# A change to a kernel

A Trainium2 kernel in raw Bass. Each change is traced through the code before it is run; then its result is given, and at the end why.

## The inputs

From the reference program:

~~~python
D_MODEL = 1024
BATCH = 1
SEQ = 1024
DEPTH = 1
HEAD_DIM = 64
SWA_Q_HEADS = 8
SWA_KV_HEADS = 2
SWA_GROUP = SWA_Q_HEADS // SWA_KV_HEADS
WINDOW = 128
BLOCK = 128
FOX_HEADS = 8
SWA_WIDTH = SWA_Q_HEADS * HEAD_DIM
SWA_KV_WIDTH = SWA_KV_HEADS * HEAD_DIM
FOX_WIDTH = FOX_HEADS * HEAD_DIM
NUM_BUCKETS = 32
MAX_DISTANCE = 128
PEER_HEADS = 8
N_KEYS = 128
N_EXPERTS = N_KEYS * N_KEYS
PEER_TOPK = 16
PEER_QDIM = 128
PEER_HALF = PEER_QDIM // 2
PEER_CHUNK = 128
N_MOD = 6
EPS = 1e-6
NEG = -1e30
IN_SPLITS = (SWA_WIDTH, SWA_KV_WIDTH, SWA_KV_WIDTH, FOX_WIDTH, FOX_WIDTH, FOX_WIDTH, FOX_HEADS, D_MODEL, D_MODEL)
IN_WIDTH = sum(IN_SPLITS)
IN_OFFSETS = tuple(int(o) for o in np.cumsum(IN_SPLITS)[:-1])
kernel_name = "gated_swa_fox_peer_hybrid"
_drawn_inputs = setup_inputs
def setup_inputs(seed: int = 0) -> dict:
    key = jax.random.key(seed)
    ks = jax.random.split(key, 20)
    f32 = jnp.float32
    nrm = lambda k, shape, s: jax.random.normal(k, shape, f32) * s
    return {
        "x": nrm(ks[0], (BATCH, SEQ, D_MODEL), 1.0),
        "c": nrm(ks[1], (BATCH, D_MODEL), 1.0),
        "norm_mix_g": 1.0 + nrm(ks[2], (DEPTH, D_MODEL), 0.02),
        "norm_ffn_g": 1.0 + nrm(ks[3], (DEPTH, D_MODEL), 0.02),
        "w_ada": nrm(ks[4], (DEPTH, D_MODEL, N_MOD * D_MODEL), 0.5 * D_MODEL ** -0.5),
        "b_ada": nrm(ks[5], (DEPTH, N_MOD * D_MODEL), 0.02),
        "w_in": nrm(ks[6], (DEPTH, D_MODEL, IN_WIDTH), D_MODEL ** -0.5),
        "b_forget": 2.0 + nrm(ks[7], (DEPTH, FOX_HEADS), 0.5),
        "sinks": nrm(ks[8], (DEPTH, SWA_Q_HEADS), 0.5),
        "w_branch_a": nrm(ks[9], (DEPTH, SWA_WIDTH, D_MODEL), SWA_WIDTH ** -0.5),
        "w_branch_b": nrm(ks[10], (DEPTH, FOX_WIDTH, D_MODEL), FOX_WIDTH ** -0.5),
        "w_out": nrm(ks[11], (DEPTH, D_MODEL, D_MODEL), D_MODEL ** -0.5),
        "rel_bias": nrm(ks[12], (NUM_BUCKETS, SWA_Q_HEADS), 0.5),
        "w_query": nrm(ks[13], (DEPTH, D_MODEL, PEER_HEADS * PEER_QDIM), D_MODEL ** -0.5),
        "sub_keys": nrm(ks[14], (DEPTH, PEER_HEADS, 2, N_KEYS, PEER_HALF), PEER_HALF ** -0.5),
        "expert_down": nrm(ks[15], (DEPTH, N_EXPERTS, D_MODEL), D_MODEL ** -0.5),
        "expert_up": nrm(ks[16], (DEPTH, N_EXPERTS, D_MODEL), 0.3),
        "final_norm_g": 1.0 + nrm(ks[17], (D_MODEL,), 0.02),
    }
def setup_inputs(seed=0):
    import zlib
    import numpy as np
    out = dict(_drawn_inputs(seed))
    spreads = {}
    factors = {'norm_mix_g': 8.0,
     'norm_ffn_g': 7.541,
     'b_ada': 4.055,
     'b_forget': 2.716,
     'sinks': 104.297,
     'rel_bias': 3.675,
     'final_norm_g': 22.616}
    for name, (base, spread) in spreads.items():
        noise = np.random.default_rng([zlib.crc32(name.encode()), seed]).standard_normal(out[name].shape)
        drawn = base * np.exp(spread * noise) if base else spread * noise
        out[name] = __import__('jax').numpy.asarray(drawn.astype(out[name].dtype))
    for name, factor in factors.items():
        out[name] = (out[name] * factor).astype(out[name].dtype)
    return out
~~~

## The kernel

This version passes the check below. Parts that the changes do not touch are left out, as marked.

~~~python
from contextlib import ExitStack
import numpy as np
import concourse.bass as bass
from concourse import mybir
F32 = mybir.dt.float32
F32R = mybir.dt.float32r
U32 = mybir.dt.uint32
BF16 = mybir.dt.bfloat16
ALU = mybir.AluOpType
ACT = mybir.ActivationFunctionType
AX = mybir.AxisListType
P = 128
D = 1024
KT = D // P
S = 1024
TT = S // P
HALF = 512
NH = S // HALF
HD = 64
# ... lines 20 to 26 left out
LINE = 384
# ... lines 28 to 32 left out
EPS = 1e-6
# ... lines 34 to 53 left out
class Memory:
    def __init__(self, nc, ctx):
        self.nc, self.ctx = nc, ctx
        self.psum = ctx.enter_context(nc.psum_tensor("psum", [P, 8, HALF], F32))
        self.count = 0
    def at(self, name, shape, kb, dt=F32):
        return self.nc.alloc_sbuf_tensor_at(name, shape, dt, offset=SBUF_BASE + int(kb * 1024))
    def sem(self, name):
        return self.nc.alloc_semaphore(name)
    def stage(self, fn, *args):
        with self.nc.cleanup_on_exit():
            fn(self.nc, self, *args)
# ... lines 66 to 77 left out
def constants(nc, m, t):
    zeroed = m.sem("const_zeroed")
    made = m.sem("const_made")
    with nc.Block() as block:
        @block.gpsimd
        def _(pool):
            nc.gpsimd.memset(t.ident[:], 0.0).then_inc(zeroed, 1)
            nc.gpsimd.memset(t.mask[:], 0.0).then_inc(zeroed, 1)
            nc.gpsimd.memset(t.ones[:], 1.0).then_inc(zeroed, 1)
            pool.wait_ge(zeroed, 3)
            nc.gpsimd.affine_select(out=t.ident[:], in_=t.ident[:], compare_op=ALU.not_equal, fill=1.0, base=0,
                                    pattern=[[-1, P]], channel_multiplier=1).then_inc(made, 1)
            nc.gpsimd.affine_select(out=t.mask[:], in_=t.mask[:], compare_op=ALU.is_ge, fill=NEG, base=0,
                                    pattern=[[-1, P]], channel_multiplier=1).then_inc(made, 1)
# ... lines 92 to 117 stand in the diff
            for src, n in ((a.c, 1), (a.b_ada, 6), (a.norm_mix_g, 1), (a.norm_ffn_g, 1)):
# ... lines 119 to 249 stand in the diff
        nc.tensor.matmul(out, l_hi(k), r_lo(k), start=False, stop=False)
        mm = nc.tensor.matmul(out, l_lo(k), r_hi(k), start=False, stop=k == steps - 1)
    return mm
def projections(nc, m, t, a):
    raw = m.at("pw_raw", [P, 2, KT, P], 156)
    w_hi = m.at("pw_hi", [P, 2, KT, P], 164, F32R)
    w_lo = m.at("pw_lo", [P, 2, KT, P], 172, F32R)
    adaw = m.at("p_adaw", [P, 2, D], 180)
    acc = [t.gate1, m.at("p_acc_shift", [P, D], 188), m.at("p_acc_scale", [P, D], 192), t.gate2]
    sg = m.at("p_sigmoid", [P, 2, D], 196)
    tmp = m.at("p_adatmp", [P, 896], 204)
    fl = m.at("p_fl", [FOX_HEADS, D], 188)
    fe = m.at("p_fe", [FOX_HEADS, D], 192)
    bfl = t.bfl
    landed = [m.sem(f"p_w_landed{i}") for i in range(2)]
    hi = m.sem("p_hi")
    lo = m.sem("p_lo")
    done = m.sem("p_done")
    out = m.sem("p_out")
    stored = [m.sem(f"p_stored{i}") for i in range(2)]
    ada_landed = [m.sem(f"p_ada_landed{i}") for i in range(2)]
    weighed = m.sem("p_weighed")
    added = m.sem("p_added")
    summed = m.sem("p_summed")
    taken = m.sem("p_taken")
    small = m.sem("p_small")
# ... lines 276 to 281 left out
    with nc.Block() as block:
        @block.sync
        def _(sp):
            w_q = a.w_in[0, :, 0:NQ * P].rearrange("(k p) (c n) -> c p k n", p=P, n=P)
            w_g = a.w_in[0, :, GATE_COL:GATE_COL + NG * P].rearrange("(k p) (c n) -> c p k n", p=P, n=P)
            def load_q(g, u):
                if isinstance(g, int):
                    pass
                else:
                    sp.wait_ge(lo, g - 1)
                sp.dma_start(raw[:, u], w_q[g]).then_inc(landed[u], 16)
# ... lines 293 to 438 left out
def values(nc, m, t, a):
# ... lines 440 to 443 left out
    small = m.sem("v_small")
    turned = m.sem("v_turned")
# ... lines 446 to 451 left out
    with nc.Block() as block:
        @block.sync
        def _(sp):
# ... lines 455 to 466 left out
            for h in range(FOX_HEADS):
                src = bass.AP(t.line_dram.tensor, h * P * LINE + P - 1, [[LINE - 1, P], [1, 2 * P]])
# ... lines 469 to 471 left out
        def _(pe):
            pe.wait_ge(small, 48)
            nc.tensor.matmul(m.psum[0:FOX_HEADS, 7, 0:LINE], rel[:], pick[:], start=True, stop=True) \
                .then_inc(lined, 1)
            for n, c in enumerate(vchunks):
                for q in range(2):
                    u = 2 * n + q
                    if u >= 4:
                        pe.wait_ge(copied, u - 3)
                    for i in range(4):
                        mm = nc.tensor.transpose(m.psum[:, u % 4, i * P:(i + 1) * P],
                                                 t.qkvT[:, c, (4 * q + i) * P:(4 * q + i + 1) * P], t.ident[:])
                    mm.then_inc(turned, 1)
        @block.vector
        def _(dve):
            dve.wait_ge(lined, 1)
            dve.wait_ge(small, 48)
            nc.vector.tensor_tensor(line[:], m.psum[0:FOX_HEADS, 7, 0:LINE], outside[:], ALU.add) \
                .then_inc(linec, 1)
            for n in range(len(vchunks)):
                for q in range(2):
                    u = 2 * n + q
                    dve.wait_ge(turned, u + 1)
                    nc.vector.tensor_copy(t.v[:, 4 * q:4 * q + 4, n * P:(n + 1) * P],
                                          m.psum[:, u % 4].rearrange("p (i c) -> p i c", c=P)).then_inc(copied, 1)
            dve.wait_ge(bands, 16 * (5 + FOX_HEADS))
            nc.vector.tensor_scalar(t.negsink[:], t.negsink[:], -1.0, None, ALU.mult).then_inc(copied, 1)
def hold(eng, t):
    eng.sem_inc(t.passed, 1)
def attention(nc, m, t):
    JOBS = [(br, par, n) for br in (0, 1) for par in (0, 1) for n in range(TT)]
    NJ = len(JOBS)
# ... lines 504 to 531 left out
    turned = m.sem("at_turned")
# ... lines 533 to 536 left out
    inv = m.sem("at_inverted")
    normed = m.sem("at_normed")
# ... lines 539 to 542 left out
    before = [sum(len(g) for g in groups[:j]) for j in range(NJ + 1)]
# ... lines 544 to 546 left out
    def after(eng, sem, count):
        at_least(eng, sem, count + 1)
# ... lines 549 to 565 left out
        for stage, ahead in stages:
# ... lines 567 to 570 left out
    with nc.Block() as block:
        @block.sync
        def _(sp):
            def load(i, par):
                h = i * 2 + par
                row = t.negf_dram[h:h + 1, :] if isinstance(h, int) else t.negf_dram[bass.ds(h, 1), :]
                sp.dma_start(nf[:, par], row.partition_broadcast(P)).then_inc(negf_in[par], 16)
            sp.dma_start(t.negf_dram, t.negF[:]).then_inc(negf_out, 16)
            sp.wait_ge(negf_out, 16)
            for par in range(2):
                load(0, par)
            with sp.Fori(0, PAIRS - 1) as i:
                for par in range(2):
                    after(sp, maxed, i * NJ + (par + 1) * TT)
                    load(i + 1, par)
# ... lines 586 to 602 left out
        def _(pe):
            for sem in (scored, turned, weighted):
                pe.sem_inc(sem, 1)
            def score(i, j):
                br, par, n = JOBS[j]
                rows = slice(par * HD, (par + 1) * HD)
# ... lines 609 to 617 left out
                for h in range(0, w, HALF):
# ... lines 619 to 623 left out
                    if diag:
                        mm = nc.tensor.matmul(flat[:, o + x - P:o + x], t.ident[:], t.mask[:],
                                              start=False, stop=True)
                mm.then_inc(scored, 1)
            def turn(i, j):
                pe.wait_ge(expd, i * NJ + (j + 1))
                k0 = keys(JOBS[j])[0]
                for x, grp in enumerate(groups[j]):
                    G = before[j] + x
                    after(pe, copied_v if G % 2 else copied_a, i * NC + G // 2)
                    for y, kt in enumerate(grp):
                        o = (4 + G % 2) * HALF + y * P
                        mm = nc.tensor.transpose(flat[:, o:o + P], scs[j % 4][:, (kt - k0) * P:(kt - k0 + 1) * P],
                                                 t.ident[:])
                    mm.then_inc(turned, 1)
            def weigh(i, j):
                br, par, n = JOBS[j]
# ... lines 641 to 647 stand in the diff
                    mm = nc.tensor.matmul(m.psum[:, 6 + j % 2, 0:HD], pT[:, j % 2, y * P:(y + 1) * P],
                                          t.v[:, kt, bass.ds(col, HD)], start=y == 0, stop=y == len(ks) - 1)
                mm.then_inc(weighted, 1)
            def pair(i, last):
                for j in range(NJ):
                    run(i, last, j, (score, AHEAD_S), (turn, 1), (weigh, 0))
            for j in range(AHEAD_S):
                score(0, j)
            turn(0, 0)
            pairs(pe, pair)
        @block.scalar
        def _(act):
            act.sem_inc(copied_a, 1)
            def exp(i, j):
                br, par, n = JOBS[j]
                w = len(keys(JOBS[j])) * P
                act.wait_ge(negated, i * NJ + (j + 1))
                nc.scalar.activation(scs[j % 4][:, 0:w], scs[j % 4][:, 0:w], ACT.Exp,
                                     bias=nm[:, j:j + 1], accum_out=rs[:, j:j + 1]).then_inc(expd, 1)
                if br == 1:
                    nc.scalar.activation(se[:, j:j + 1], t.negsink[:, bass.ds(i * 2 + par, 1)], ACT.Exp,
                                         bias=nm[:, j:j + 1], scale=-1.0).then_inc(sunk, 1)
            def copy(i, j):
                copies(act, lambda o, x: nc.scalar.activation(o, x, ACT.Copy), 0, copied_a, i, j)
            def pair(i, last):
                for j in range(NJ):
                    run(i, last, j, (exp, AHEAD_S), (copy, 1))
                    if j == 0:
                        after(act, scored, i * NJ)
                        hold(act, t)
                        nc.scalar.activation(q_st[:, 1], t.qkvT[:, i], ACT.Copy, scale=SCALE).then_inc(q_win, 1)
# ... lines 679 to 683 left out
            nc.scalar.activation(q_st[:, 0], t.qkvT[:, 6], ACT.Copy, scale=SCALE).then_inc(q_fox, 1)
# ... lines 685 to 689 left out
        def _(dve):
            for sem in (maxed, copied_v, normed):
# ... lines 692 to 739 left out
def mixing(nc, m, t, a):
    KB = 4
    oT_hi = m.at("mx_oT_hi", [P, 2 * KB, S], 52, F32R)
    oT_lo = m.at("mx_oT_lo", [P, 2 * KB, S], 84, F32R)
    raw = m.at("mx_raw", [P, 2, 2 * KB, P], 180)
    w_hi = m.at("mx_w_hi", [P, 2, 2 * KB, P], 188, F32R)
    w_lo = m.at("mx_w_lo", [P, 2, 2 * KB, P], 196, F32R)
    gate = m.at("mx_gate", [P, 2, 2, S], 20)
    part = m.at("mx_part", [P, 2, S], 36)
    mix = m.at("mx_sum", [P, 2, S], 44)
    landed = [m.sem(f"mx_w_landed{i}") for i in range(2)]
    gated = [m.sem(f"mx_gate_landed{i}") for i in range(2)]
    turned = m.sem("mx_turned")
    o_hi = m.sem("mx_o_hi")
    o_lo = m.sem("mx_o_lo")
    hi = m.sem("mx_hi")
    lo = m.sem("mx_lo")
    done = m.sem("mx_done")
    scaled = m.sem("mx_scaled")
    summed = m.sem("mx_summed")
    m_hi = m.sem("mx_m_hi")
    m_lo = m.sem("mx_m_lo")
    UNITS = 2 * KB * NH
    with nc.Block() as block:
# ... lines 764 to 805 left out
        def _(act):
# ... lines 807 to 816 left out
            def step(g, u, last=False):
# ... lines 818 to 831 left out
        def _(dve):
            for x in range(UNITS):
# ... lines 834 to 836 left out
                nc.vector.tensor_tensor(oT_lo[:, c, cols], m.psum[:, x % 8], oT_hi[:, c, cols].bitcast(F32),
                                        ALU.subtract).then_inc(o_lo, 1)
            def step(g, u):
                dve.wait_ge(done, g + 1)
                dve.wait_ge(gated[u], (g - u) * 16 + 32)
                for br in range(2):
                    if not (isinstance(g, int) and g == 0):
                        dve.wait_ge(summed, g)
                    b = 4 * u + 2 * br
                    nc.vector.tensor_tensor(part[:, br], m.psum[:, b:b + 2].rearrange("p b n -> p (b n)"),
                                            gate[:, u, br], ALU.mult).then_inc(scaled, 1)
                dve.wait_ge(scaled, g * 2 + 2)
                if not (isinstance(g, int) and g < 2):
                    dve.wait_ge(m_lo, g - 1)
                nc.vector.tensor_tensor(mix[:, u], part[:, 0], part[:, 1], ALU.add).then_inc(summed, 1)
            peeled(dve, 0, KT, 2, step)
        @block.gpsimd
        def _(pool):
            def rest(g, u):
                pool.wait_ge(hi, g + 1)
                nc.gpsimd.tensor_tensor(w_lo[:, u], raw[:, u], w_hi[:, u].bitcast(F32), ALU.subtract) \
                    .then_inc(lo, 1)
            def step(g, u, last=False):
# ... lines 860 to 862 left out
                hold(pool, t)
                nc.gpsimd.tensor_tensor(t.mixT_lo[:, g], mix[:, u], t.mixT_hi[:, g].bitcast(F32), ALU.subtract) \
                    .then_inc(m_lo, 1)
            rest(0, 0)
# ... lines 867 to 943 stand in the diff
    if count > 2 * unroll:
        with eng.Fori(1, count // unroll - 1) as i:
            for u in range(unroll):
                body(i * unroll + (first + u), u)
    for u in range(unroll):
        body(first + count - unroll + u, u)
def at_least(eng, sem, value):
    if not (isinstance(value, int) and value <= 0):
        eng.wait_ge(sem, value)
class Ahead:
    def __init__(self, nc, m, t, a, name, first, count):
        self.nc, self.m, self.t, self.a = nc, m, t, a
        self.first, self.count = first, count
        self.full = m.at(name + "downT", [P, D], 168)
        self.raw = m.at(name + "down", [P, 2, D], 172)
        self.hi = m.at(name + "downT_hi", [P, 2, KT, P], 180, F32R)
        self.lo = [m.at(name + "downT_lo0", [P, KT, P], 188, F32R), m.at(name + "downT_lo1", [P, KT, P], 15, F32R)]
        self.out = m.at(name + "gelu", [P, 2, S], 7)
        self.landed = [m.sem(f"{name}down_landed{i}") for i in range(2)]
        self.turned = m.sem(name + "turned")
# ... lines 964 to 966 left out
        self.stored = [m.sem(f"{name}gelu_stored{i}") for i in range(2)]
    def load(self, sp, n, u):
        at_least(sp, self.turned, n - 1)
        e = n + self.first
        rows = slice(e * P, (e + 1) * P) if isinstance(e, int) else bass.ds(e * P, P)
        sp.dma_start(self.raw[:, u], self.a.expert_down[0, rows, :]).then_inc(self.landed[u], 16)
    def store(self, sp, n, u):
# ... lines 974 to 976 left out
        sp.dma_start(dst, self.out[:, u]).then_inc(self.stored[u], 16)
    def turn(self, pe, n, u):
        pe.wait_ge(self.landed[u], (n - u) * 8 + 16)
        at_least(pe, self.lo_done, n)
        for k in range(KT):
            mm = self.nc.tensor.transpose(self.m.psum[:, 2 + k // 4, (k % 4) * P:(k % 4 + 1) * P],
                                          self.raw[:, u, k * P:(k + 1) * P], self.t.ident[:])
        mm.then_inc(self.turned, 1)
    def split(self, act, n, u):
        act.wait_ge(self.turned, n + 1)
        at_least(act, self.lo_done, n)
        turned = self.m.psum[:, 2:4].rearrange("p b n -> p (b n)")
# ... lines 989 to 997 left out
    def product(self, out, u, h, k):
        cols = slice(h * HALF, (h + 1) * HALF)
        mm = self.nc.tensor.matmul
        mm(out, self.hi[:, u, k], self.t.hT_hi[:, k, cols], start=k == 0, stop=False)
        mm(out, self.hi[:, u, k], self.t.hT_lo[:, k, cols], start=False, stop=False)
        return mm(out, self.lo[u][:, k], self.t.hT_hi[:, k, cols], start=False, stop=k == KT - 1)
# ... lines 1004 to 1015 left out
def routing(nc, m, t, a):
    ah = Ahead(nc, m, t, a, "ra_", 0, AHEAD_ROUTING)
    raw = m.at("r_raw", [P, 2, KT, P], 84)
    w_hi = m.at("r_hi", [P, 2, KT, P], 92, F32R)
    w_lo = m.at("r_lo", [P, 2, KT, P], 100, F32R)
# ... lines 1021 to 1039 left out
    landed = [m.sem(f"r_w_landed{i}") for i in range(2)]
# ... lines 1041 to 1044 left out
    hi = m.sem("r_hi_done")
    lo = m.sem("r_lo_done")
# ... lines 1047 to 1050 left out
    x1 = m.sem("r_first_places")
# ... lines 1052 to 1072 left out
    UNITS = 6
# ... lines 1074 to 1078 left out
    with nc.Block() as block:
        @block.sync
        def _(sp):
            sp.dma_start(knat[:], a.sub_keys[0].rearrange("h s k d -> k (h s) d")).then_inc(keysl, 16)
            w_q = a.w_query[0].rearrange("(k p) (c n) -> c p k n", p=P, n=P)
            def load_w(g, u):
                at_least(sp, lo, g - 1)
                sp.dma_start(raw[:, u], w_q[g]).then_inc(landed[u], 16)
# ... lines 1087 to 1374 left out
    turned = m.sem("g_turned")
    copied = m.sem("g_copied")
    hi = m.sem("g_hi_done")
    lo = m.sem("g_lo_done")
# ... lines 1379 to 1382 left out
    done = m.sem("g_done")
    out_s = m.sem("g_out")
    a_done = m.sem("g_ahead_done")
    stored = t.table_stored
# ... lines 1387 to 1512 left out
def experts(nc, m, t, a):
    acc = t.acc
# ... lines 1515 to 1527 left out
    turned = m.sem("e_turned")
# ... lines 1529 to 1533 left out
    w_hi = m.sem("e_w_hi_done")
    w_lo = m.sem("e_w_lo_done")
# ... lines 1536 to 1549 left out
    with nc.Block() as block:
# ... lines 1551 to 1589 left out
            def turn(g, u):
                pe.wait_ge(l_land[u], (g - u) * 8 + 16)
                for k in range(KT):
                    mm = nc.tensor.transpose(m.psum[:, 2 + k // 4, (k % 4) * P:(k % 4 + 1) * P],
                                             left[:, u, k * P:(k + 1) * P], t.ident[:])
                mm.then_inc(turned, 1)
# ... lines 1596 to 1650 left out
        def _(dve):
# ... lines 1652 to 1668 left out
            def step(g, q, ahead):
# ... lines 1670 to 1688 left out
        def _(pool):
            def step(g, q, ahead):
                pool.wait_ge(w_hi, g + 1)
                nc.gpsimd.tensor_tensor(W_lo[:, q], Gc[:, q % 2], W_hi[:, q].bitcast(F32), ALU.subtract) \
                    .then_inc(w_lo, 1)
                pool.wait_ge(u_hi, g + 1)
                nc.gpsimd.tensor_tensor(U_lo[:, q], Uraw[:, q % 2], U_hi[:, q].bitcast(F32), ALU.subtract) \
                    .then_inc(u_lo, 1)
            both(pool, step)
def final(nc, m, t, a, out):
    xin = m.at("f_x", [P, 4, D], 20)
    prod = m.at("f_prod", [P, 2, D], 36)
    junk = m.at("f_junk", [P, 2, D], 44)
    res = m.at("f_out", [P, 2, D], 52)
    gf = m.at("f_gain", [P, D], 60)
    ssq = m.at("f_ssq", [P, TT], 64)
    mean = m.at("f_mean", [P, TT], 64.25)
    std = m.at("f_std", [P, TT], 64.5)
    rstd = m.at("f_rstd", [P, TT], 64.75)
    landed = [m.sem(f"f_landed{i}") for i in range(4)]
    gl = m.sem("f_gain_landed")
    gated = m.sem("f_gated")
    added = m.sem("f_added")
    squared = m.sem("f_squared")
    meand = m.sem("f_meaned")
    root = m.sem("f_root")
    inv = m.sem("f_inv")
    ready = m.sem("f_ready")
    stored = [m.sem(f"f_stored{i}") for i in range(2)]
    with nc.Block() as block:
        @block.sync
        def _(sp):
            sp.dma_start(gf[:], a.final_norm_g.rearrange("(o d) -> o d", o=1).partition_broadcast(P)) \
                .then_inc(gl, 16)
            for i in range(TT):
                if i >= 4:
                    sp.wait_ge(added, i - 3)
                sp.dma_start(xin[:, i % 4], t.x1[i * P:(i + 1) * P, :]).then_inc(landed[i % 4], 16)
            for i in range(TT):
                sp.wait_ge(ready, i + 1)
                sp.dma_start(out[0, i * P:(i + 1) * P, :], res[:, i % 2]).then_inc(stored[i % 2], 16)
            for s in range(2):
                sp.wait_ge(stored[s], 16 * TT // 2)
        @block.scalar
        def _(act):
            for i in range(TT):
                act.wait_ge(added, i + 1)
                if i >= 2:
                    act.wait_ge(squared, i - 1)
                nc.scalar.activation(junk[:, i % 2], t.acc[:, i], ACT.Square, accum_out=ssq[:, i:i + 1]) \
                    .then_inc(squared, 1)
            act.wait_ge(meand, 1)
            nc.scalar.activation(std[:], mean[:], ACT.Sqrt).then_inc(root, 1)
# ... lines 1742 to 1761 left out
class Arrays:
    def __init__(self, args, line_const):
# ... lines 1764 to 1767 left out
        self.w_ada = args["w_ada"]
# ... lines 1769 to 1774 left out
        self.w_out = args["w_out"]
# ... lines 1776 to 1784 left out
def build(nc, args, line_const, out):
    a = Arrays(args, line_const)
    with ExitStack() as ctx:
# ... lines 1788 to 1791 left out
        t.ident = m.at("ident", [P, P], 0)
# ... lines 1793 to 1795 left out
        t.cols = m.at("cols", [P, 9 * KT], 2)
        t.ccol = t.cols[:, 0:KT]
        t.bcol = t.cols[:, KT:7 * KT]
        t.gcol = t.cols[:, 7 * KT:9 * KT].rearrange("p (n k) -> p n k", k=KT)
        t.cact = m.at("cact", [P, KT], 2.3125)
        t.shift = m.at("shift", [P, 2, KT], 2.5)
        t.gain = m.at("gain", [P, 2, KT], 2.625)
# ... lines 1803 to 1805 left out
        t.gate1 = m.at("gate1", [P, D], 7)
        t.negF = m.at("negF", [FOX_HEADS, S], 15)
        t.hT_hi = m.at("hT_hi", [P, KT, S], 20, F32R)
        t.hT_lo = m.at("hT_lo", [P, KT, S], 52, F32R)
# ... lines 1810 to 1813 left out
        t.o = m.at("o", [P, 2, TT, HALF], 20)
        t.mixT_hi = m.at("mixT_hi", [P, KT, S], 116, F32R)
        t.mixT_lo = m.at("mixT_lo", [P, KT, S], 148, F32R)
        t.route = m.at("route", [P, 3, TT, P], 192)
        t.acc = m.at("acc", [P, TT, D], 84)
        t.gates = m.dram("gates", [2 * KT, P, S])
        t.line_dram = m.dram("bias_line", [FOX_HEADS, P, LINE])
        t.negf_dram = m.dram("negf_rows", [FOX_HEADS, S])
        t.x1 = m.dram("x1", [S, D])
# ... lines 1823 to 1836 stand in the diff
        m.stage(final, t, a, out)
_INS = ["x", "c", "norm_mix_g", "norm_ffn_g", "w_ada", "b_ada", "w_in", "b_forget", "sinks", "w_branch_a",
        "w_branch_b", "w_out", "rel_bias", "w_query", "sub_keys", "expert_down", "expert_up", "final_norm_g"]
def kernel(**inputs):
# ... lines 1841 to 1846 left out
    for name in _INS:
        arr = _np.ascontiguousarray(inputs[name])
        arrays[f"in_{name}"] = arr
        args[name] = nc.dram_tensor(f"in_{name}", arr.shape, _mybir.dt.from_np(arr.dtype),
# ... lines 1851 to 1858 left out
~~~

## The check

Each version is built for the chip and then run in the instruction-level simulator with its race detector on. The run must end, and the outputs must be finite and agree with the reference within bounds. A version can fail by a data race, a semaphore race, a deadlock, NaN or inf, wrong values, a read of memory that it has not written, or a refusal by the build. The simulator fills memory that was never written with NaN and refuses most reads of bytes that still belong to an earlier tile.

## Change 1, to the kernel above

~~~diff
--- before.py
+++ after.py
@@ -92,26 +92,104 @@
             nc.gpsimd.iota(t.iota[:], pattern=[[1, P]], base=0, channel_multiplier=0,
                            allow_small_or_imprecise_dtypes=True).then_inc(made, 1)
             pool.wait_ge(made, 3)
-def modulation(nc, m, t, a):
-    w = m.at("mod_w", [P, 2, KT, D], 84)
-    acc = m.at("mod_acc", [P, 2, D], 148)
-    sig = m.at("mod_sig", [P, KT], 156)
-    small = m.sem("mod_small_landed")
-    landed = [m.sem(f"mod_w_landed{i}") for i in range(2)]
-    act = m.sem("mod_sigmoid")
-    silu = m.sem("mod_silu")
-    step = m.sem("mod_acc_step")
-    summed = m.sem("mod_summed")
-    cols = m.sem("mod_cols")
-    rows = m.at("mod_rows", [9 * KT, P], 157)
-    turned = m.sem("mod_turned")
-    columns = m.sem("mod_columns")
+class NormEnd:
+    UNITS = NH * KT
+    FULL = 4
+    GRP = TT // NH
+    def __init__(self, nc, m, t, name, which, rows, scaled, banks, kb):
+        self.nc, self.m, self.t, self.which = nc, m, t, which
+        self.rows, self.scaled, self.banks = rows, scaled, banks
+        self.full = m.at(name + "full", [P, self.FULL, HALF], kb)
+        self.turned = m.sem(name + "turned")
+        self.affine = m.sem(name + "affine")
+        self.hi = m.sem(name + "hi")
+        self.lo_pool = m.sem(name + "lo_pool")
+        self.lo_dve = m.sem(name + "lo_dve")
+    def turn(self, pe, u):
+        g, k = divmod(u, KT)
+        if k == 0:
+            pe.wait_ge(self.scaled, self.GRP * (g + 1))
+        if u >= self.banks:
+            pe.wait_ge(self.affine, u - self.banks + 1)
+        for i in range(self.GRP):
+            mm = self.nc.tensor.transpose(self.m.psum[:, u % self.banks, i * P:(i + 1) * P],
+                                          self.rows[:, self.GRP * g + i, k * P:(k + 1) * P], self.t.ident[:])
+        mm.then_inc(self.turned, 1)
+    def lo(self, eng, engine, sem, u):
+        g, k = divmod(u, KT)
+        cols = slice(g * HALF, (g + 1) * HALF)
+        eng.wait_ge(self.hi, u + 1)
+        engine.tensor_tensor(self.t.hT_lo[:, k, cols], self.full[:, u % self.FULL],
+                             self.t.hT_hi[:, k, cols].bitcast(F32), ALU.subtract).then_inc(sem, 1)
+    def vector(self, dve):
+        nc, t = self.nc, self.t
+        for u in range(self.UNITS + 1):
+            if u < self.UNITS:
+                k = u % KT
+                dve.wait_ge(self.turned, u + 1)
+                if u >= self.FULL:
+                    dve.wait_ge(self.lo_dve if u % 2 else self.lo_pool, (u - self.FULL) // 2 + 1)
+                nc.vector.tensor_scalar(self.full[:, u % self.FULL], self.m.psum[:, u % self.banks],
+                                        t.gain[:, self.which, k:k + 1], t.shift[:, self.which, k:k + 1],
+                                        ALU.mult, ALU.add).then_inc(self.affine, 1)
+            if u % 2 == 0 and u:
+                self.lo(dve, nc.vector, self.lo_dve, u - 1)
+    def scalar(self, act):
+        for u in range(self.UNITS):
+            g, k = divmod(u, KT)
+            act.wait_ge(self.affine, u + 1)
+            self.nc.scalar.activation(self.t.hT_hi[:, k, g * HALF:(g + 1) * HALF], self.full[:, u % self.FULL],
+                                      ACT.Copy).then_inc(self.hi, 1)
+    def pool(self, pool):
+        for u in range(0, self.UNITS, 2):
+            self.lo(pool, self.nc.gpsimd, self.lo_pool, u)
+def first_norm(nc, m, t, a):
+    SLOTS = 4
+    BANKS = 6
+    x = m.at("fn_x", [P, TT, D], 84)
+    w = m.at("fn_w", [P, SLOTS, 2 * D], 116)
+    acc = m.at("fn_acc", [P, 2, D], 148)
+    sig = m.at("fn_sig", [P, KT], 156)
+    junk = m.at("fn_junk", [P, 2, D], 158)
+    ssq = m.at("fn_ssq", [P, TT], 166)
+    std = m.at("fn_std", [P, TT], 166.25)
+    rstd = m.at("fn_rstd", [P, TT], 166.5)
+    rows = m.at("fn_rows", [9 * KT, P], 167)
+    x_landed = [m.sem(f"fn_x_landed{i}") for i in range(TT)]
+    w_landed = [m.sem(f"fn_w_landed{i}") for i in range(SLOTS)]
+    small = m.sem("fn_small_landed")
+    act_sig = m.sem("fn_sigmoid")
+    silu = m.sem("fn_silu")
+    step = m.sem("fn_acc_step")
+    summed = m.sem("fn_summed")
+    cols = m.sem("fn_cols")
+    cturned = m.sem("fn_columns_turned")
+    columns = m.sem("fn_columns")
+    squared = m.sem("fn_squared")
+    mean = m.sem("fn_mean")
+    root = m.sem("fn_root")
+    inv = m.sem("fn_inv")
+    scaled = m.sem("fn_scaled")
+    end = NormEnd(nc, m, t, "fn_", 0, x, scaled, BANKS, 168)
+    GRP = end.GRP
     with nc.Block() as block:
         @block.sync
         def _(sp):
-            for j in range(2):
-                sp.dma_start(w[:, j], a.w_ada[0, :, j * D:(j + 1) * D].rearrange("(k p) n -> p k n", p=P)) \
-                    .then_inc(landed[j], 16)
+            def load_x(i):
+                sp.dma_start(x[:, i], a.x[0, i * P:(i + 1) * P, :]).then_inc(x_landed[i], 16)
+            def load_w(k):
+                if k >= SLOTS:
+                    sp.wait_ge(step, 2 * (k - SLOTS + 1))
+                sp.dma_start(w[:, k % SLOTS], a.w_ada[0, k * P:(k + 1) * P, 0:2 * D]) \
+                    .then_inc(w_landed[k % SLOTS], 16)
+            for i in range(GRP):
+                load_x(i)
+            for k in range(2):
+                load_w(k)
+            for i in range(GRP, TT):
+                load_x(i)
+            for k in range(2, KT):
+                load_w(k)
         @block.gpsimd
         def _(pool):
             at = 0
@@ -119,131 +197,78 @@
                 pool.dma_start(rows[at:at + n * KT, :], src[0].rearrange("(k p) -> k p", p=P)).then_inc(small, 16)
                 at += n * KT
             pool.wait_ge(small, 64)
+            end.pool(pool)
         @block.scalar
-        def _(act_e):
-            act_e.wait_ge(turned, 1)
-            nc.scalar.activation(t.cols[:], m.psum[:, 1, 0:9 * KT], ACT.Copy).then_inc(columns, 1)
-            act_e.wait_ge(columns, 1)
-            nc.scalar.activation(sig[:], t.ccol[:], ACT.Sigmoid).then_inc(act, 1)
+        def _(act):
+            act.wait_ge(cturned, 1)
+            nc.scalar.activation(t.cols[:], m.psum[:, 6, 0:9 * KT], ACT.Copy).then_inc(columns, 1)
+            act.wait_ge(columns, 1)
+            nc.scalar.activation(sig[:], t.ccol[:], ACT.Sigmoid).then_inc(act_sig, 1)
+            for g in range(NH):
+                for i in range(GRP * g, GRP * g + GRP):
+                    act.wait_ge(x_landed[i], 16)
+                    if i >= 2:
+                        act.wait_ge(squared, i - 1)
+                    nc.scalar.activation(junk[:, i % 2], x[:, i], ACT.Square, accum_out=ssq[:, i:i + 1]) \
+                        .then_inc(squared, 1)
+                act.wait_ge(mean, g + 1)
+                nc.scalar.activation(std[:, GRP * g:GRP * g + GRP], ssq[:, GRP * g:GRP * g + GRP], ACT.Sqrt) \
+                    .then_inc(root, 1)
+            end.scalar(act)
         @block.vector
         def _(dve):
-            dve.wait_ge(act, 1)
+            def scale(g):
+                c = slice(GRP * g, GRP * g + GRP)
+                dve.wait_ge(squared, GRP * (g + 1))
+                nc.vector.tensor_scalar(ssq[:, c], ssq[:, c], 1.0 / D, EPS, ALU.mult, ALU.add).then_inc(mean, 1)
+                dve.wait_ge(root, g + 1)
+                nc.vector.reciprocal(rstd[:, c], std[:, c]).then_inc(inv, 1)
+                dve.wait_ge(inv, g + 1)
+                for i in range(GRP * g, GRP * g + GRP):
+                    nc.vector.tensor_scalar(x[:, i], x[:, i], rstd[:, i:i + 1], None, ALU.mult) \
+                        .then_inc(scaled, 1)
+            dve.wait_ge(act_sig, 1)
             nc.vector.tensor_tensor(t.cact[:], t.ccol[:], sig[:], ALU.mult).then_inc(silu, 1)
             dve.wait_ge(silu, 1)
             for k in range(KT):
                 for j in range(2):
+                    part = w[:, k % SLOTS, j * D:(j + 1) * D]
                     if k == 0:
-                        dve.wait_ge(landed[j], 16)
-                        nc.vector.tensor_scalar(acc[:, j], w[:, j, k], t.cact[:, k:k + 1], None, ALU.mult) \
+                        if j == 0:
+                            dve.wait_ge(w_landed[0], 16)
+                        nc.vector.tensor_scalar(acc[:, j], part, t.cact[:, k:k + 1], None, ALU.mult) \
                             .then_inc(step, 1)
                     else:
+                        if j == 0:
+                            dve.wait_ge(w_landed[k % SLOTS], 16 * (k // SLOTS + 1))
                         dve.wait_ge(step, 2 * k - 1 + j)
-                        nc.vector.scalar_tensor_tensor(out=acc[:, j], in0=w[:, j, k], scalar=t.cact[:, k:k + 1],
+                        nc.vector.scalar_tensor_tensor(out=acc[:, j], in0=part, scalar=t.cact[:, k:k + 1],
                                                        in1=acc[:, j], op0=ALU.mult, op1=ALU.add).then_inc(step, 1)
+                if k == 1 or k == 4:
+                    scale(k // 4)
             dve.wait_ge(summed, 1)
-            nc.vector.tensor_tensor(t.shift[:, 0], m.psum[:, 0, 0:KT], t.bcol[:, 0:KT], ALU.add).then_inc(cols, 1)
-            nc.vector.tensor_tensor(t.gain[:, 0], m.psum[:, 0, KT:2 * KT], t.bcol[:, KT:2 * KT], ALU.add) \
+            nc.vector.tensor_tensor(t.shift[:, 0], m.psum[:, 7, 0:KT], t.bcol[:, 0:KT], ALU.add).then_inc(cols, 1)
+            nc.vector.tensor_tensor(t.gain[:, 0], m.psum[:, 7, KT:2 * KT], t.bcol[:, KT:2 * KT], ALU.add) \
                 .then_inc(cols, 1)
             dve.wait_ge(cols, 2)
             nc.vector.scalar_tensor_tensor(out=t.gain[:, 0], in0=t.gain[:, 0], scalar=1.0, in1=t.gcol[:, 0],
                                            op0=ALU.add, op1=ALU.mult).then_inc(cols, 1)
+            dve.wait_ge(cols, 3)
+            end.vector(dve)
         @block.tensor
         def _(pe):
             pe.wait_ge(small, 64)
-            nc.tensor.transpose(m.psum[:, 1, 0:9 * KT], rows[:], t.ident[0:9 * KT, 0:9 * KT]).then_inc(turned, 1)
+            nc.tensor.transpose(m.psum[:, 6, 0:9 * KT], rows[:], t.ident[0:9 * KT, 0:9 * KT]).then_inc(cturned, 1)
+            for u in range(BANKS):
+                end.turn(pe, u)
             pe.wait_ge(step, 2 * KT)
             for j in range(2):
                 for k in range(KT):
-                    mm = nc.tensor.matmul(m.psum[:, 0, j * KT + k:j * KT + k + 1], acc[:, j, k * P:(k + 1) * P],
+                    mm = nc.tensor.matmul(m.psum[:, 7, j * KT + k:j * KT + k + 1], acc[:, j, k * P:(k + 1) * P],
                                           t.ones[:, 0:1], start=True, stop=True)
             mm.then_inc(summed, 1)
-def norm(nc, m, t, which, src):
-    n = f"n{which}_"
-    GRP = 4
-    xin = m.at(n + "x", [P, GRP, D], 84)
-    xn = m.at(n + "xn", [P, GRP, D], 100)
-    junk = m.at(n + "junk", [P, 2, D], 116)
-    full = m.at(n + "full", [P, 2, HALF], 124)
-    ssq = m.at(n + "ssq", [P, TT], 129)
-    std = m.at(n + "std", [P, TT], 130)
-    rstd = m.at(n + "rstd", [P, TT], 131)
-    landed = [m.sem(f"{n}landed{i}") for i in range(GRP)]
-    squared = m.sem(n + "squared")
-    mean = m.sem(n + "mean")
-    root = m.sem(n + "root")
-    inv = m.sem(n + "inv")
-    scaled = m.sem(n + "scaled")
-    turned = m.sem(n + "turned")
-    affine = m.sem(n + "affine")
-    hi = m.sem(n + "hi")
-    lo = m.sem(n + "lo")
-    with nc.Block() as block:
-        @block.sync
-        def _(sp):
-            for i in range(TT):
-                if i >= GRP:
-                    sp.wait_ge(scaled, i - GRP + 1)
-                sp.dma_start(xin[:, i % GRP], src[i * P:(i + 1) * P, :]).then_inc(landed[i % GRP], 16)
-        @block.scalar
-        def _(act):
-            for g in range(NH):
-                for i in range(GRP * g, GRP * g + GRP):
-                    act.wait_ge(landed[i % GRP], 16 * (i // GRP + 1))
-                    if i >= 2:
-                        act.wait_ge(squared, i - 1)
-                    nc.scalar.activation(junk[:, i % 2], xin[:, i % GRP], ACT.Square,
-                                         accum_out=ssq[:, i:i + 1]).then_inc(squared, 1)
-                act.wait_ge(mean, g + 1)
-                nc.scalar.activation(std[:, GRP * g:GRP * g + GRP], ssq[:, GRP * g:GRP * g + GRP], ACT.Sqrt) \
-                    .then_inc(root, 1)
-                for k in range(KT):
-                    u = g * KT + k
-                    act.wait_ge(affine, u + 1)
-                    nc.scalar.activation(t.hT_hi[:, k, g * HALF:(g + 1) * HALF], full[:, u % 2], ACT.Copy) \
-                        .then_inc(hi, 1)
-        @block.vector
-        def _(dve):
-            for g in range(NH):
-                cols = slice(GRP * g, GRP * g + GRP)
-                dve.wait_ge(squared, GRP * (g + 1))
-                nc.vector.tensor_scalar(ssq[:, cols], ssq[:, cols], 1.0 / D, EPS, ALU.mult, ALU.add) \
-                    .then_inc(mean, 1)
-                dve.wait_ge(root, g + 1)
-                nc.vector.reciprocal(rstd[:, cols], std[:, cols]).then_inc(inv, 1)
-                dve.wait_ge(inv, g + 1)
-                if g >= 1:
-                    dve.wait_ge(turned, KT * g)
-                for i in range(GRP * g, GRP * g + GRP):
-                    nc.vector.tensor_scalar(xn[:, i % GRP], xin[:, i % GRP], rstd[:, i:i + 1], None, ALU.mult) \
-                        .then_inc(scaled, 1)
-                for k in range(KT):
-                    u = g * KT + k
-                    dve.wait_ge(turned, u + 1)
-                    if u >= 2:
-                        dve.wait_ge(lo, u - 1)
-                    nc.vector.tensor_scalar(full[:, u % 2], m.psum[:, u % 4], t.gain[:, which, k:k + 1],
-                                            t.shift[:, which, k:k + 1], ALU.mult, ALU.add).then_inc(affine, 1)
-        @block.gpsimd
-        def _(pool):
-            for g in range(NH):
-                for k in range(KT):
-                    u = g * KT + k
-                    pool.wait_ge(hi, u + 1)
-                    cols = slice(g * HALF, (g + 1) * HALF)
-                    nc.gpsimd.tensor_tensor(t.hT_lo[:, k, cols], full[:, u % 2],
-                                            t.hT_hi[:, k, cols].bitcast(F32), ALU.subtract).then_inc(lo, 1)
-        @block.tensor
-        def _(pe):
-            for g in range(NH):
-                pe.wait_ge(scaled, GRP * (g + 1))
-                for k in range(KT):
-                    u = g * KT + k
-                    if u >= 4:
-                        pe.wait_ge(affine, u - 3)
-                    for i in range(GRP):
-                        mm = nc.tensor.transpose(m.psum[:, u % 4, i * P:(i + 1) * P],
-                                                 xn[:, i, k * P:(k + 1) * P], t.ident[:])
-                    mm.then_inc(turned, 1)
+            for u in range(BANKS, end.UNITS):
+                end.turn(pe, u)
 def three_pass(nc, out, l_hi, l_lo, r_hi, r_lo, steps):
     for k in range(steps):
         nc.tensor.matmul(out, l_hi(k), r_hi(k), start=k == 0, stop=False)
@@ -641,7 +666,7 @@
                 G = before[j + 1]
                 after(pe, copied_a, i * NC + (G + 1) // 2)
                 after(pe, copied_v, i * NC + G // 2)
-                after(pe, normed, i * NJ + (j - 1))
+                after(pe, normed, i * NJ + max(j - 1, 0))
                 ks = keys(JOBS[j])
                 for y, kt in enumerate(ks):
                     col = i * P + (P + par * HD) if br == 0 else (i // 2) * HD
@@ -867,77 +892,126 @@
             looped(pool, 0, KT - 2, 2, step)
             step(KT - 2, 0)
             step(KT - 1, 1, last=True)
-def out_projection(nc, m, t, a):
-    raw = m.at("op_raw", [P, 2, KT, HALF], 20)
-    w_hi = m.at("op_hi", [P, KT, HALF], 52, F32R)
-    w_lo = m.at("op_lo", [P, KT, HALF], 68, F32R)
-    xin = m.at("op_x", [P, TT, HALF], 84)
-    y = m.at("op_y", [P, 4, HALF], 100)
-    z = m.at("op_z", [P, 4, HALF], 108)
-    landed = [m.sem(f"op_w_landed{i}") for i in range(NH)]
-    xl = [m.sem(f"op_x_landed{i}") for i in range(NH)]
-    hi = m.sem("op_hi_done")
-    lo = m.sem("op_lo_done")
+def out_and_norm(nc, m, t, a):
+    SLOTS = 4
+    GRP = TT // NH
+    w_hi = m.at("op_hi", [P, KT, D], 20, F32R)
+    w_lo = m.at("op_lo", [P, KT, D], 52, F32R)
+    x = m.at("op_x", [P, TT, D], 84)
+    raw = m.at("op_raw", [P, SLOTS, D], 180)
+    y = m.at("op_y", [P, 2, HALF], 196)
+    junk = m.at("op_junk", [P, D], 200)
+    ssq = m.at("op_ssq", [P, TT], 204)
+    mean = m.at("op_mean", [P, TT], 204.25)
+    std = m.at("op_std", [P, TT], 204.5)
+    rstd = m.at("op_rstd", [P, TT], 204.75)
+    w_landed = [m.sem(f"op_w_landed{i}") for i in range(SLOTS)]
+    x_landed = [m.sem(f"op_x_landed{i}") for i in range(NH)]
+    hi = m.sem("op_w_hi")
+    lo = m.sem("op_w_lo")
     done = m.sem("op_done")
     gated = m.sem("op_gated")
     added = m.sem("op_added")
-    stored = [m.sem(f"op_stored{i}") for i in range(4)]
+    squared = m.sem("op_squared")
+    meaned = m.sem("op_mean_done")
+    root = m.sem("op_root")
+    inv = m.sem("op_inv")
+    scaled = m.sem("op_scaled")
+    stored = m.sem("op_stored")
+    end = NormEnd(nc, m, t, "op_n_", 1, x, scaled, 8, 180)
     with nc.Block() as block:
         @block.sync
         def _(sp):
-            for h in range(NH):
-                cols = slice(h * HALF, (h + 1) * HALF)
-                sp.dma_start(raw[:, h], a.w_out[0, :, cols].rearrange("(k p) n -> p k n", p=P)) \
-                    .then_inc(landed[h], 16)
-                if h:
-                    sp.wait_ge(added, TT * h)
-                sp.dma_start(xin[:], a.x[0, :, cols].rearrange("(i p) n -> p i n", p=P)).then_inc(xl[h], 16)
+            for k in range(KT):
+                if k >= SLOTS:
+                    sp.wait_ge(lo, k - SLOTS + 1)
+                sp.dma_start(raw[:, k % SLOTS], a.w_out[0, k * P:(k + 1) * P, :]).then_inc(w_landed[k % SLOTS], 16)
+                if k >= KT - NH:
+                    h = k - (KT - NH)
+                    rows = slice(h * GRP * P, (h + 1) * GRP * P)
+                    sp.dma_start(x[:, h * GRP:(h + 1) * GRP], a.x[0, rows, :].rearrange("(i p) n -> p i n", p=P)) \
+                        .then_inc(x_landed[h], 16)
+            for i in range(TT):
+                sp.wait_ge(added, 2 * i + 2)
+                sp.dma_start(t.x1[i * P:(i + 1) * P, :], x[:, i]).then_inc(stored, 16)
+            sp.wait_ge(stored, 16 * TT)
         @block.scalar
         def _(act):
-            for h in range(NH):
-                act.wait_ge(landed[h], 16)
-                if h:
-                    act.wait_ge(done, TT * h)
-                for k in range(KT):
-                    nc.scalar.activation(w_hi[:, k], raw[:, h, k], ACT.Copy).then_inc(hi, 1)
+            for k in range(KT):
+                act.wait_ge(w_landed[k % SLOTS], 16 * (k // SLOTS + 1))
+                nc.scalar.activation(w_hi[:, k], raw[:, k % SLOTS], ACT.Copy).then_inc(hi, 1)
+            for i in range(TT):
+                act.wait_ge(added, 2 * i + 2)
+                if i >= 1:
+                    act.wait_ge(squared, i)
+                nc.scalar.activation(junk[:], x[:, i], ACT.Square, accum_out=ssq[:, i:i + 1]).then_inc(squared, 1)
+                if i % GRP == GRP - 1:
+                    g = i // GRP
+                    act.wait_ge(meaned, g + 1)
+                    nc.scalar.activation(std[:, GRP * g:GRP * g + GRP], mean[:, GRP * g:GRP * g + GRP], ACT.Sqrt) \
+                        .then_inc(root, 1)
+            act.wait_ge(done, NH * TT)
+            end.scalar(act)
         @block.gpsimd
         def _(pool):
-            for h in range(NH):
-                for k in range(KT):
-                    pool.wait_ge(hi, h * KT + k + 1)
-                    nc.gpsimd.tensor_tensor(w_lo[:, k], raw[:, h, k], w_hi[:, k].bitcast(F32), ALU.subtract) \
-                        .then_inc(lo, 1)
-            for g in range(NH * TT):
-                h, i = divmod(g, TT)
-                pool.wait_ge(added, g + 1)
-                pool.dma_start(t.x1[i * P:(i + 1) * P, h * HALF:(h + 1) * HALF], z[:, g % 4]) \
-                    .then_inc(stored[g % 4], 16)
-            for s in range(4):
-                pool.wait_ge(stored[s], 16 * NH * TT // 4)
+            for k in range(KT):
+                pool.wait_ge(hi, k + 1)
+                nc.gpsimd.tensor_tensor(w_lo[:, k], raw[:, k % SLOTS], w_hi[:, k].bitcast(F32), ALU.subtract) \
+                    .then_inc(lo, 1)
+            end.pool(pool)
         @block.tensor
         def _(pe):
-            for g in range(NH * TT):
-                h, i = divmod(g, TT)
-                pe.wait_ge(lo, KT * (h + 1))
-                if g >= 8:
-                    pe.wait_ge(gated, g - 7)
+            def product(b, i, h, k):
                 rows = slice(i * P, (i + 1) * P)
-                three_pass(nc, m.psum[:, g % 8], lambda k: t.mixT_hi[:, k, rows], lambda k: t.mixT_lo[:, k, rows],
-                           lambda k: w_hi[:, k], lambda k: w_lo[:, k], KT).then_inc(done, 1)
+                cols = slice(h * HALF, (h + 1) * HALF)
+                out = m.psum[:, b]
+                nc.tensor.matmul(out, t.mixT_hi[:, k, rows], w_hi[:, k, cols], start=k == 0, stop=False)
+                nc.tensor.matmul(out, t.mixT_hi[:, k, rows], w_lo[:, k, cols], start=False, stop=False)
+                return nc.tensor.matmul(out, t.mixT_lo[:, k, rows], w_hi[:, k, cols], start=False,
+                                        stop=k == KT - 1)
+            for k in range(KT):
+                pe.wait_ge(lo, k + 1)
+                for b in range(NH * GRP):
+                    mm = product(b, b // NH, b % NH, k)
+                    if k == KT - 1:
+                        mm.then_inc(done, 1)
+            for g in range(NH * GRP, NH * TT):
+                pe.wait_ge(gated, g - 7)
+                for k in range(KT):
+                    mm = product(g - NH * GRP, g // NH, g % NH, k)
+                mm.then_inc(done, 1)
+            pe.wait_ge(gated, NH * TT)
+            for u in range(end.UNITS):
+                end.turn(pe, u)
         @block.vector
         def _(dve):
+            def scale(g):
+                c = slice(GRP * g, GRP * g + GRP)
+                dve.wait_ge(squared, GRP * (g + 1))
+                nc.vector.tensor_scalar(mean[:, c], ssq[:, c], 1.0 / D, EPS, ALU.mult, ALU.add) \
+                    .then_inc(meaned, 1)
+                dve.wait_ge(root, g + 1)
+                nc.vector.reciprocal(rstd[:, c], std[:, c]).then_inc(inv, 1)
+                dve.wait_ge(inv, g + 1)
+                for i in range(GRP * g, GRP * g + GRP):
+                    dve.wait_ge(stored, 16 * (i + 1))
+                    nc.vector.tensor_scalar(x[:, i], x[:, i], rstd[:, i:i + 1], None, ALU.mult) \
+                        .then_inc(scaled, 1)
             for g in range(NH * TT):
-                h, i = divmod(g, TT)
+                i, h = divmod(g, NH)
+                cols = slice(h * HALF, (h + 1) * HALF)
                 dve.wait_ge(done, g + 1)
-                if g >= 4:
-                    dve.wait_ge(added, g - 3)
-                nc.vector.tensor_tensor(y[:, g % 4], m.psum[:, g % 8], t.gate1[:, h * HALF:(h + 1) * HALF],
-                                        ALU.mult).then_inc(gated, 1)
+                if g >= 2:
+                    dve.wait_ge(added, g - 1)
+                nc.vector.tensor_tensor(y[:, g % 2], m.psum[:, g % 8], t.gate1[:, cols], ALU.mult) \
+                    .then_inc(gated, 1)
                 dve.wait_ge(gated, g + 1)
-                dve.wait_ge(xl[h], 16)
-                if g >= 4:
-                    dve.wait_ge(stored[g % 4], 16 * (g // 4))
-                nc.vector.tensor_tensor(z[:, g % 4], y[:, g % 4], xin[:, i], ALU.add).then_inc(added, 1)
+                dve.wait_ge(x_landed[i // GRP], 16)
+                nc.vector.tensor_tensor(x[:, i, cols], x[:, i, cols], y[:, g % 2], ALU.add).then_inc(added, 1)
+                if g == NH * TT - 4:
+                    scale(0)
+            scale(1)
+            end.vector(dve)
 def steps(eng, first, count, unroll, body):
     for u in range(unroll):
         body(first + u, u)
@@ -1823,14 +1897,12 @@
         t.gelus = m.dram("gelus_ahead", [AHEAD, P, S])
         t.table = m.dram("gate_table", [P, S // TABLE_TOKENS * N_CHUNKS * TABLE_TOKENS])
         m.stage(constants, t)
-        m.stage(modulation, t, a)
-        m.stage(norm, t, 0, a.x[0])
+        m.stage(first_norm, t, a)
         m.stage(projections, t, a)
         m.stage(values, t, a)
         m.stage(attention, t)
         m.stage(mixing, t, a)
-        m.stage(out_projection, t, a)
-        m.stage(norm, t, 1, t.x1)
+        m.stage(out_and_norm, t, a)
         m.stage(routing, t, a)
         m.stage(gate_table, t, a)
         m.stage(experts, t, a)
~~~

### Trace

**Step 1. The hunks, in order.**
- Hunk 1: `modulation` becomes `NormEnd` plus `first_norm`. It touches SBUF 84–176 KiB, PSUM banks 0–7, and new semaphores `fn_*`.
- Hunk 2: `norm` is removed. Bank 7 replaces bank 0 for the column sums, and bank 6 replaces bank 1 for the column transpose.
- Hunk 3: in attention's `weigh`, the wait on `normed` uses `max(j - 1, 0)`.
- Hunk 4: `out_projection` becomes `out_and_norm`. It touches SBUF 20–205 KiB, banks 0–7, and one semaphore `stored` where there were four.
- Hunk 5: the stage list calls the new functions.

**Step 2. Layout of `first_norm`.** The ranges are `x` 84–116, `w` 4·2·4 KiB = 116–148, `acc` 148–156, `sig` 156, `junk` 158–166, `ssq`/`std`/`rstd` 166–166.53, `rows` 167–167.5, and `full` 4·2 KiB = 168–176. `hT_hi` and `hT_lo` fill 20–84. Nothing overlaps.

**Step 3. Does the weight ring lose a chunk?** Four slots, and `load_w(4)` waits `step >= 2`, which is both halves of k=0. `load_w(7)` waits 8, which is k=3. The vector engine waits `w_landed[k % SLOTS]` at `16 * (k // SLOTS + 1)`: 16 for k=0..3 and 32 for k=4..7. The second load on a slot's semaphore is issued only after the vector engine consumed the first, so one DMA per semaphore is in flight. `x_landed` has one semaphore per tile. Both close.

**Step 4. Can the interleaved `scale` stall?** `scale(k // 4)` runs at k=1 (g=0) and k=4 (g=1). It needs `squared >= 4`, then 8. ScalarE squares tiles 0–3, waits `mean >= 1`, takes the root, then squares 4–7 and waits `mean >= 2`. The vector engine needs `w_landed` for k=0..4, and chunk 4 needs only `step >= 2`, already issued. No cycle. The in-place write of `x[:, i]` follows `squared`, which follows both the landing and ScalarE's read. `ssq` for tiles 4–7 is in other columns than those rewritten for g=0.

**Step 5. TensorE order in `first_norm`.** The column transpose goes to bank 6. Turns 0–5 go to banks 0–5 and need `scaled >= 4`. Then `step >= 16`, the sums into bank 7, and turns 6–15. The vector engine waits `summed` before `end.vector`, and turns 0–5 need nothing from `affine`. Turn 6 waits `affine >= 1`, turn 8 waits `scaled >= 8`, turn 15 waits `affine >= 10`. That is consistent with six banks. `cols >= 3` stands before gain is read as a scalar operand, as the Trainium skill's VectorE page demands of same-engine reads.

**Step 6. `NormEnd`'s `full` slots.** For u=4 the wait is `lo_pool >= 1` (unit 0), for u=5 `lo_dve >= 1` (unit 1), for u=15 `lo_dve >= 6` (unit 11). The vector engine's low part for unit u−1 is issued at even u: unit 1 at u=2, unit 3 at u=4, unit 15 at u=16. Each is issued before it is needed. `lo` waits `hi >= u + 1`, so ScalarE's read of the slot is finished too. Operands of the subtract are SBUF on both engines, legal for GpSimd. This closes.

**Step 7. Attention.** `after` adds one. For i=0, j=0 the wait becomes `normed >= 1`, where it used to ask for 0, which is met at once; the vector engine's opening loop names `normed`, though its body is left out. TensorE's own list shows `sem_inc(sem, 1)` in the same form. For i≥1, j=0 it asks for the last normalisation of the preceding pair, whose `weigh` was issued earlier. The j=1 wait already has that value. The vector engine's order is left out, so a stall there cannot be excluded or shown.

**Step 8. Layout of `out_and_norm`.** `w_hi` 20–52, `w_lo` 52–84, `x` 84–116, `mixT` 116–180, `raw` 180–196, `y` 196–200, `junk` 200–204, statistics 204–204.78. `full` at 180–188 lies over `raw`, and `hT` over `w_hi`/`w_lo`. Is either reused early? `full` is first written after `turned`, after TensorE's `gated >= 16`, after every `lo`, hence after all reads of `raw`. ScalarE waits `done >= 16` before writing `hT_hi`, and `hT_lo` follows `hi`. Both are ordered.

**Step 9. The product.** Groups 0–7 run k-outer on eight separate banks, each with `start=k == 0`, so no zero region is shared. Group 8 waits `gated >= 1`, group 15 waits `gated >= 8`, freeing banks 0 and 7. `done` rises in g order. `y[:, g % 2]` waits `added >= g - 1`, which is group g−2. These close.

**Step 10. The stores of `x1`.** The sync engine runs `sp.wait_ge(added, 2 * i + 2)` then `sp.dma_start(t.x1[...], x[:, i]).then_inc(stored, 16)`, for i=0..7, with no wait on an earlier store. All eight raise the same `stored`. The vector engine's `scale` does `dve.wait_ge(stored, 16 * (i + 1))` and then overwrites `x[:, i]`, the bytes that store i reads. Can another store's increments satisfy that wait?

`scale(0)` runs at g=12, with `added` at 13, so stores 0–5 may already be issued. For i=0 the wait is 16. The sixteen units may be, for instance, ten from store 0 and six from store 1. The Trainium skill's DMA page says each engine posts its own +1, that completion is not FIFO per issuing engine, and that two in-flight DMAs on one semaphore can pass such a wait before the first has landed; it asks for one semaphore per in-flight slot.

Does some other line separate them? Between stores only `added` is waited for, and that comes from the vector engine, which at that point has not waited on `stored`. So stores 0 and 1 are truly unordered. At i=3 the wait is 64 with up to six stores, 96 increments, possible. Only i=7, at 128, is the full total.

The consequence is twofold: an intermediate wait that different increments can meet, and therefore an overwrite of `x[:, i]` while store i may still read it.

**Step 11. Remaining places.** `x` loads have one semaphore per half. `w_landed` reuse is gated by `lo`. The final `sp.wait_ge(stored, 16 * TT)` is a total and safe. The stage list drops no producer: `t.cols`, gain and shift are still written in `first_norm`.

**Step 12. Weighing.** The one definite defect is Step 10, in the stage after mixing. Attention's wait rests partly on unseen lines and looks benign. Any issue order leaves the `stored` waits ambiguous, so the semaphore race is expected to be reported first, with a data race on `x` as the alternative. A pass would need the detector to treat same-queue stores as ordered.

Verdict before the run: it fails with a semaphore race (chance of passing: 22 in 100).

### Result

The version failed with a semaphore race.

~~~text
SemaphoreRace: DVE (I-6023) waits for semaphore $119 op_stored >= 16, which can be met by SP (I-5334) (incremented it to 16) and also by SP (I-5344) (incremented it to 96): on hardware the wait may pass after either.
~~~

## Trying a fix

Step 10 found this fault. DVE's wait `op_stored >= 16` in `scale(0)` can be met by SP I-5334, which brings the count to 16, or by I-5344, at 96 the sixth store's total. Each outstanding store of `x[:, i]` needs its own semaphore; no other printed place repeats the slip.

~~~diff
--- before.py
+++ after.py
@@ -918,5 +918,5 @@
     inv = m.sem("op_inv")
     scaled = m.sem("op_scaled")
-    stored = m.sem("op_stored")
+    stored = [m.sem(f"op_stored{i}") for i in range(TT)]
     end = NormEnd(nc, m, t, "op_n_", 1, x, scaled, 8, 180)
     with nc.Block() as block:
@@ -934,6 +934,7 @@
             for i in range(TT):
                 sp.wait_ge(added, 2 * i + 2)
-                sp.dma_start(t.x1[i * P:(i + 1) * P, :], x[:, i]).then_inc(stored, 16)
-            sp.wait_ge(stored, 16 * TT)
+                sp.dma_start(t.x1[i * P:(i + 1) * P, :], x[:, i]).then_inc(stored[i], 16)
+            for i in range(TT):
+                sp.wait_ge(stored[i], 16)
         @block.scalar
         def _(act):
@@ -995,5 +996,5 @@
                 dve.wait_ge(inv, g + 1)
                 for i in range(GRP * g, GRP * g + GRP):
-                    dve.wait_ge(stored, 16 * (i + 1))
+                    dve.wait_ge(stored[i], 16)
                     nc.vector.tensor_scalar(x[:, i], x[:, i], rstd[:, i:i + 1], None, ALU.mult) \
                         .then_inc(scaled, 1)
~~~

Each `stored[i]` receives exactly 16 increments from one store, so the wait before `x[:, i]` is overwritten can only mean that this store has finished. The final loop still covers all eight stores. Seven more semaphores are needed; the message's number $119 leaves room below 256. Since the run stopped in this stage, a fault in `NormEnd`'s reuse of `raw` or in a later stage could still show, but the printed waits order that reuse. Chance of passing: 88 in 100.

The patched version passed the check.

The pass confirms that the race on the store semaphore is gone and that no fault behind it fails the check; the patched version was not run on a chip. The patch cures the fault: each overwrite of `x[:, i]` waits for its own store's full 16. It keeps the change's in-place normalisation and the overlap of the stores, at the price of seven more semaphores. The last `scale` wait and the closing wait were already totals.

## Why change 1 failed

Rule, from the DMA page of the Trainium skill: engines finish independently, completion is not FIFO per issuing engine, and a wait for less than the total of the DMAs in flight on one semaphore does not show that a particular one has finished. One semaphore per in-flight slot avoids this. Before the change, `stored[g % 4]` was waited for before its slot of `z` was reused, so each semaphore had one store in flight.

A chip could be harmed too. `scale` could overwrite `x[:, i]` while its store still reads it, putting normalised rows into `x1`, which `final` reads (not run).

The trace in hindsight. The forecast was right, and Step 10 decided it. Its arithmetic holds on a recount, and so does its remark that only i=7 waits for the full total of 128.

Step 7 rested partly on left-out lines, the vector engine's attention body, and said so. The patched version keeps the `max(j - 1, 0)` wait and passed, so in the simulator that wait does not stall.

The overwrite of `x[:, i]` named in Steps 10 and 12 is a consequence of the same shared semaphore, not a second fault. In the patched version `stored[i]` holds each overwrite behind its own store.

To carry over. When several DMAs raise one semaphore, check every wait for an intermediate multiple of 16. It is safe when each increment that it does not count is ordered after the wait, or after the increments that it counts. Otherwise, of the waits on that semaphore, only one for the full total of the DMAs that may be in flight shows that a particular one has finished.
